# A change to a kernel

A Trainium2 kernel in raw Bass. Each change is traced through the code before it is run; then its result is given, and at the end why.

## The inputs

From the reference program:

~~~python
D_MODEL = 1024
BATCH = 1
SEQ = 512
DEPTH = 1
CHUNK = 64
QBLK = 128
N_MIXERS = 4
N_MEM = 256
ATT_HEADS = 16
ATT_HD = D_MODEL // ATT_HEADS
ML_HEADS = 4
ML_DK = D_MODEL // 2 // ML_HEADS
ML_DV = D_MODEL // ML_HEADS
GLA_HEADS = 4
GLA_DK = D_MODEL // 2 // GLA_HEADS
GLA_DV = D_MODEL // GLA_HEADS
GLA_RANK = 16
GLA_TAU = 16.0
XA_HEADS = 4
XA_HD = D_MODEL // XA_HEADS
D_FF = 2816
CONV_W = 3
DN_ALPHA = (2.0 * DEPTH) ** 0.25
DN_BETA = (8.0 * DEPTH) ** -0.25
LN_EPS = 1e-5
RMS_EPS = 1e-6
FOX_F_BIAS = 2.0
ML_F_BIAS = 3.0
SB_IN = 3 * D_MODEL
FOX_IN = 3 * D_MODEL + ATT_HEADS
ML_WIDTHS = [ML_HEADS * ML_DK, ML_HEADS * ML_DK, ML_HEADS * ML_DV, ML_HEADS * ML_DV, ML_HEADS, ML_HEADS]
GLA_WIDTHS = [GLA_HEADS * GLA_DK, GLA_HEADS * GLA_DK, GLA_HEADS * GLA_DV, GLA_HEADS * GLA_DV, GLA_RANK]
F32 = jnp.float32
HEAD_A = 64
N_HEADS_A = 8
C_A = N_HEADS_A * HEAD_A
R_DECAY = 64
R_ICLR = 64
R_VRES = 32
GN_EPS = HEAD_A * 1e-5
C_B = 512
C_C = 512
N_POOL_GROUPS = 4
def setup_inputs(seed=0):
    out = dict(first_inputs(seed))
    for name, value in second_inputs(seed + 1).items():
        if name != "x":
            out[name + "_2"] = value
    return out
def setup_inputs(seed=0):
    import zlib
    import numpy as np
    out = dict(_drawn_inputs(seed))
    spreads = {}
    factors = {'ffn_conv_b': 4.148,
     'rwkv_w_up_2': 28.766,
     'rwkv_a0_2': 4.333,
     'rwkv_k_k_2': 13.595,
     'rwkv_gn_b_2': 7.606,
     'rwkv_k_a_2': 2.693}
    for name, (base, spread) in spreads.items():
        noise = np.random.default_rng([zlib.crc32(name.encode()), seed]).standard_normal(out[name].shape)
        drawn = base * np.exp(spread * noise) if base else spread * noise
        out[name] = __import__('jax').numpy.asarray(drawn.astype(out[name].dtype))
    for name, factor in factors.items():
        out[name] = (out[name] * factor).astype(out[name].dtype)
    return out
~~~

## The kernel

This version passes the check below. Parts that the changes do not touch are left out, as marked.

~~~python
import numpy as np
from contextlib import ExitStack
import concourse.bass as bass
from concourse import mybir
F32 = mybir.dt.float32
F32R = mybir.dt.float32r
ALU = mybir.AluOpType
ACT = mybir.ActivationFunctionType
P = 128
SEQ = 512
MEM = 256
D = 1024
KB = D // P
HD_A = 64
PAIRS = D // P
XA_HEADS = 4
D_FF = 2816
FFB = D_FF // P
NS = SEQ // P
# ... lines 20 to 25 left out
DECAY = -float(np.exp(-0.5))
# ... lines 27 to 38 left out
DOWN_UNITS = 3
# ... lines 40 to 58 left out
    V0[_name] = _v
    _v += _n
VEC = _v
# ... lines 62 to 68 stand in the diff
    C0[_name] = _c
    _c += _n
CONST = _c
# ... lines 72 to 79 stand in the diff
OUT_PLACE = PE_TILES + POOL_TILES + DVE_TILES
def build_block(nc, w, xT, memT, vec, const, small, pool_count, outT):
    ctx = ExitStack()
    with ctx:
        def sem(name):
            return ctx.enter_context(nc.semaphore(name))
        def at(name, shape, kb, dt=F32):
            assert -2 * RING <= kb and BASE + int(kb * 1024) + 4 * int(np.prod(shape[1:])) <= nc.sbuf_usable_end, name
            return nc.alloc_sbuf_tensor_at(name, shape, dt, offset=BASE + int(kb * 1024))
# ... lines 89 to 92 left out
        H = at("H", [P, KB, SEQ], 32)
        x_hi = at("x_hi", [P, KB, SEQ], 48, F32R)
        x_lo = at("x_lo", [P, KB, SEQ], 64, F32R)
# ... lines 96 to 105 stand in the diff
        sqv = at("sqv", [P, 2, SEQ], 109.5)
        rstd = at("rstd", [P, SEQ], 113.5)
        zero = at("zero", [P, SEQ], 113.5)
        A0 = 115.5
# ... lines 110 to 125 left out
        vT_sb = at("vT_sb", [P, SEQ], A0 + 52)
        v_sb = at("v_sb", [P, NS, P], A0 + 54)
        q_hi = at("q_hi", [P, SEQ], A0 + 89, F32R)
        q_lo = at("q_lo", [P, SEQ], A0 + 91, F32R)
# ... lines 130 to 140 stand in the diff
        mv_lo = at("mv_lo", [P, MEM // P, D], A0 + 40, F32R)
        pT_lo = at("pT_lo", [P, 2, MEM // P, SEQ], A0 + 89, F32R)
        mk_hi = at("mk_hi", [P, KB, MEM], A0 + 81, F32R)
# ... lines 144 to 161 left out
        extra_lo = [at(f"extra_lo{j}", [P, UNIT], kb, F32R) for j, kb in enumerate(EXTRA_AT)]
        extra_stage = [at(f"extra_stage{j}", [P, UNIT], kb) for j, kb in enumerate(EXTRA_AT)]
        extra_hi = [at(f"extra_hi{j}", [P, UNIT], kb + 4, F32R) for j, kb in enumerate(EXTRA_AT)]
# ... lines 165 to 216 left out
        t_hi = [at(f"t_hi{n}", [P, QB, HS], hi, F32R) for n, (hi, lo) in enumerate(T_AT)]
        t_lo = [at(f"t_lo{n}", [P, QB, HS], lo, F32R) for n, (hi, lo) in enumerate(T_AT)]
        t_val = [at(f"t_val{n}", [P, QB, HS], lo) for n, (hi, lo) in enumerate(T_AT)]
        S_AT = (A0 + 88, 24, 28, A0 + 92)
        s_hi = [at(f"s_hi{n}", [P, UNIT // 2], kb, F32R) for n, kb in enumerate(S_AT)]
        s_lo = [at(f"s_lo{n}", [P, UNIT // 2], kb + 2, F32R) for n, kb in enumerate(S_AT)]
        s_val = [at(f"s_val{n}", [P, UNIT // 2], kb + 2) for n, kb in enumerate(S_AT)]
# ... lines 224 to 226 left out
        ps = ctx.enter_context(nc.psum_tensor("ps", [P, 8, 512], F32))
# ... lines 228 to 230 left out
        def LORA_BANK(part, j):
            return 4 + 2 * (j % 2) + part
        def SIG_MADE(part, j):
            return 4 * (j // 2) + 2 * part + j % 2 + 1
# ... lines 235 to 238 left out
        def scores(h):
            return ps[:, 2 + 3 * h:5 + 3 * h, :].rearrange("p b n -> p (b n)")
        def C(name, n=P):
            return con[:, C0[name]:C0[name] + n]
        def V(name, j=0):
            return vcol[:, bass.ds(V0[name] + j, 1)]
        ident = C("ident")
# ... lines 246 to 265 left out
        def xo_cols(n):
            half = XO_PARTS[n][1]
            return slice(0, SEQ) if half is None else HALF[half]
# ... lines 269 to 274 left out
        con_in = sem("con_in")
        mem_in = [sem(f"mem_in{a}") for a in range(2)]
        whi_made = sem("whi_made")
# ... lines 278 to 284 stand in the diff
        m_split = sem("m_split")
        mv_turned = sem("mv_turned")
# ... lines 287 to 294 left out
        CREDIT = 2
# ... lines 296 to 306 left out
        BEFORE = {s: {n: sum(list(c.values())[:k]) for k, n in enumerate(c)} for s, c in EACH.items()}
        NORMS = {"wo": 0, "xo": 1, "down": 2}
# ... lines 309 to 320 left out
        h_made = sem("h_made")
        xhi_made = sem("xhi_made")
# ... lines 323 to 333 stand in the diff
        sb_pv = sem("sb_pv")
        sb_ohi = sem("sb_ohi")
# ... lines 336 to 435 left out
        link_s = sem("link")
        block = ctx.enter_context(nc.Block())
        @block.sync
        def _(sp):
# ... lines 440 to 444 left out
            sp.dma_start(con[:], const[:, 0:C0["levels"]]).then_inc(con_in, 16)
# ... lines 446 to 500 left out
        def _(pe):
            pe.sem_inc(unit_done, CREDIT)
            def product(out, u, slot, hi, lo, ready=None, blocks=8, k0=0, last_k=None, done=True, between=None):
                pe.wait_ge(wlo_made, 2 * u + 1)
                for k in range(blocks):
                    if k == 4:
                        pe.wait_ge(wlo_made, 2 * u + 2)
                    if between is not None and k in between:
                        between[k]()
                    if ready is not None:
                        pe.wait_ge(*ready(k))
                    if slot is None:
# ... lines 513 to 516 left out
                    end = k0 + k == (blocks - 1 if last_k is None else last_k)
                    pe.matmul(out, wl, hi(k), start=first, stop=False)
                    pe.matmul(out, wh, lo(k), start=False, stop=False)
                    mm = pe.matmul(out, wh, hi(k), start=False, stop=end)
                if done:
                    mm.then_inc(unit_done, 1)
            def two_products(u, hi, lo, hi_ready, lo_ready, order=None, ahead=None, turn=0):
# ... lines 524 to 534 left out
                for at_n, (n, k) in enumerate(order):
                    b, slot = (u + n + turn) % 2, (u + n) % RING
                    if ahead is not None and at_n in ahead:
# ... lines 538 to 589 left out
            def mem_product(u, bank, at=MEM, between=None):
                product(ps[:, bank, at:at + MEM], u, u % RING, lambda k: m_hi[:, k, :], lambda k: m_lo[:, k, :], between=between)
            def turn_mem_v(n, bank):
                pe.wait_ge(evac, V_UNITS[n] + 1 + CREDIT)
# ... lines 594 to 602 stand in the diff
                    for h in range(2):
                        mm = pe.matmul(ps[64 * h:64 * h + 64, bank, SEQ - n:SEQ], v_sb[:, i, 64 * h:64 * h + 64],
                                       soft[h][:, o:o + n], start=(i == 0), stop=(i == NS - 1), skip_group_check=True)
                mm.then_inc(sb_pv, 1)
            def both_scores(g):
                pe.wait_ge(evac, PAIR_UNIT[g] + CREDIT)
                if 1 <= g <= V_PAIRS:
                    pe.wait_ge(mv_taken, 2 * g - 1 + CREDIT)
# ... lines 611 to 646 stand in the diff
                    mm = pe.transpose(ps[:, 0, i * P:(i + 1) * P], vT_sb[:, i * P:(i + 1) * P], ident)
                mm.then_inc(sb_vturn, 1)
            def pair(g):
                u = PAIR_UNIT[g]
                both_scores(g)
                product(ps[:, 0, :], u, u % RING, x_rows, x_rows_lo)
# ... lines 653 to 675 stand in the diff
                    mem_product(u + 4, 7)
                if g == 0:
                    pe.wait_ge(mv_taken, 1 + CREDIT)
                    mem_product(u + 5, 4)
                if g < PAIRS - 2:
                    pe.wait_ge(evac, u + 3 + CREDIT)
                pv(g)
            for g in range(PAIRS - 1):
                pair(g)
            last = PAIRS - 1
            both_scores(last)
            product(ps[:, 0, :], U0["wo"] - 1, (U0["wo"] - 1) % RING, x_rows, x_rows_lo)
            def wo_sums():
                for n, (made, key, src) in enumerate(((acc_made, "acc_made", "acc"), (acc2_made, "acc2_made", "acc2"))):
                    pe.wait_ge(made, KB + BEFORE[key]["wo"])
                    pe.matmul(ps[:, 2 + n, :], C("mean"), norm_tile("wo", src)[:], start=True, stop=True).then_inc(sums_done, 1)
            def tiles(n, hi, lo, hi_ready, lo_ready, order=None, ahead=None, evacuated=True):
                if evacuated:
# ... lines 694 to 701 left out
            def last_halves(hi, lo):
# ... lines 703 to 717 left out
                for half in range(2):
                    if half:
                        pe.wait_ge(evac, KB + 1 + (EV0["out"] + CREDIT))
                    for n, k in enumerate(PE_TILES):
                        pe.matmul(ps[:, ADD_BANK[half][n], HALF[0]], ident, H[:, k, HALF[half]], start=True, stop=False)
                    for n, k in enumerate(PE_TILES):
                        pe.wait_ge(fin0_s, KB // 2 * half + k // 2 + 1)
                        pe.matmul(ps[:, ADD_BANK[half][n], HALF[0]], ident, Y[:, k, HALF[half]], start=False, stop=True).then_inc(sums_done, 1)
            def half_sums(half):
                o = ps[:, SUM_BANK[half], HALF[0]]
                pe.wait_ge(acc2_made, KB + BEFORE["acc2_made"]["out"])
                pe.matmul(o, C("mean"), acc2[:, HALF[half]], start=True, stop=False)
                pe.wait_ge(sq_made, KB + half + BEFORE["sq_made"]["out"])
                pe.matmul(o, C("mean"), sqv[:, (KB - 1) % 2, HALF[half]], start=False, stop=True).then_inc(sums_done, 1)
            def tile(n, t, hi, lo, between=None):
# ... lines 733 to 739 left out
                product(ps[:, bank, :], u, u % RING, hi, lo, between=between)
            def o_rows(k):
                return o_hi[:, k, :]
            def o_rows_lo(k):
                return o_lo[:, k, :]
# ... lines 745 to 752 stand in the diff
                if h >= 1:
                    pe.wait_ge(xa_exp, NS * h)
                pe.wait_ge(evac, EV0["xq"] + CREDIT + 2 * h + 2)
                pe.wait_ge(xa_split, XA_KEYS[h])
                for n, (q, k) in enumerate(((xq_hi, mk_hi), (xq_hi, mk_lo), (xq_lo, mk_hi))):
                    if n == 2:
                        pe.wait_ge(xa_split, XA_KEYS[h] + 2)
                    for t in range(NS):
                        for d in range(2):
                            mm = pe.matmul(ps[:, 2 + t // 2, (t % 2) * MEM:(t % 2 + 1) * MEM],
                                           q[:, 2 * h + d, t * P:(t + 1) * P], k[:, 2 * h + d, :],
                                           start=(n == 0 and d == 0 and t % 2 == 0), stop=(n == 2 and d == 1), skip_group_check=True)
                mm.then_inc(xa_scored, 1)
            def xa_turn(h):
# ... lines 767 to 769 left out
                for m in range(MEM // P):
                    for t in range(NS):
                        mm = pe.transpose(ps[:, 4 + m, t * P:(t + 1) * P], prob[:, h % 2, t, m * P:(m + 1) * P], ident)
                    mm.then_inc(xa_turned, 1)
            def xa_values(h):
# ... lines 775 to 778 left out
                for d in range(2):
                    cols = slice((2 * h + d) * P, (2 * h + d + 1) * P)
                    for n, (v, p) in enumerate(((mv_lo, pT_hi), (mv_hi, pT_hi), (mv_hi, pT_lo))):
# ... lines 782 to 801 left out
            def xo_sums(half, parts=range(2)):
                for n in parts:
                    made, src, bank = ((acc_made, acc, XO_MEAN[half]), (acc2_made, acc2, XO_VAR[half]))[n]
                    pe.wait_ge(made, BEFORE["acc_made" if n == 0 else "acc2_made"]["xo"] + 8 + 2 * half)
                    pe.matmul(ps[:, bank, HALF[half]], C("mean"), src[:, HALF[half]], start=True, stop=True).then_inc(sums_done, 1)
            def xo_half(t, half, between):
                u, o = U0["xo"] + t, ps[:, XO_BANK[half][t], HALF[half]]
                for k in range(KB):
                    if not half and k % 4 == 0:
                        pe.wait_ge(wlo_made, 2 * u + 1 + k // 4)
                    if k in between:
                        between[k]()
# ... lines 814 to 877 left out
            def down_tile(t, u, bank, first=False, between=None):
                for c in range(DOWN_UNITS):
                    product(ps[:, bank, :], u + c, (u + c) % RING,
# ... lines 881 to 883 left out
                            between=between if c == DOWN_UNITS - 1 else None)
# ... lines 885 to 892 left out
            def joint_sums():
                for n, (at_n, src) in enumerate(((MU, acc), (VAR, acc2), (GB, acc5), (GY, acc4), (ROOT2, acc3))):
                    pe.wait_ge(acc_made, acc_done(KB - 1, (0, 2, 1, 3, 4)[n]))
                    pe.matmul(joint_place(0, at_n), C("mean"), src[:, HALF[0]], start=True, stop=True).then_inc(sums_done, 1)
            def joint_early():
                for at_n, src in ((MU, acc), (VAR, acc2), (GB, acc5), (GY, acc4), (ROOT2, acc3)):
                    pe.matmul(joint_place(1, at_n), C("mean"), src[:, HALF[1]], start=at_n in (MU, GB, GY), stop=False,
                              skip_group_check=True)
            def joint_late(src, table):
                for at_n, m in table:
                    pe.matmul(joint_place(1, at_n), m, src, start=False, stop=True, skip_group_check=True).then_inc(sums_done, 1)
# ... lines 904 to 928 left out
            pe.matmul(ps[:, 2, 0:3 * KB], C("mean"), gcol[:, 0:3, :].rearrange("p a n -> p (a n)"), start=True, stop=True).then_inc(sums_done, 1)
# ... lines 930 to 1079 left out
            def state_product(c):
                pe.wait_ge(ch_sa_s, c + 1)
                for j in range(CA):
                    for n in range(2):
                        for r in range(2):
                            h = 2 * j + r
                            with_b = sa[:, h * HD_A:(h + 1) * HD_A]
                            mm = pe.matmul(ps[half(r), 4, j * HD_A:(j + 1) * HD_A], tok[:, n, j, half(r)],
                                           tok[:, 2, j, half(r)] if n else with_b, start=(n == 0), stop=(n == 1),
                                           skip_group_check=True)
                mm.then_inc(ch_smm_s, 1)
            def y_product(c):
                pe.wait_ge(ch_sa_s, c + 1)
                for n in range(0 if c else 1, 3):
                    for h in (range(8) if n else (0, 1, 4, 5, 2, 3, 6, 7)):
# ... lines 1095 to 1101 left out
                        else:
                            mm = pe.matmul(o, tok[:, 2, j, r], M[c % 2][:, h, 1, :], start=False, stop=True,
                                           skip_group_check=True)
# ... lines 1105 to 1252 left out
            def seventh(out, wh, wl, hi, lo, start=False):
                for k in range(QB):
                    cols = slice(k * P, (k + 1) * P)
                    pe.matmul(out, wl[:, cols], hi(k), start=start and k == 0, stop=False, skip_group_check=True)
                    pe.matmul(out, wh[:, cols], lo(k), start=False, stop=False, skip_group_check=True)
                    mm = pe.matmul(out, wh[:, cols], hi(k), start=False, stop=(k == QB - 1), skip_group_check=True)
# ... lines 1259 to 1326 left out
                    step(i, m, U0["branch"] + 3 * m, i)
            tiles("out", lambda k: mg_hi[:, k, :], lambda k: mg_lo[:, k, :], lambda k: (mg_hi_made_s, k + 1),
# ... lines 1329 to 1335 stand in the diff
                    act.wait_ge(extra_in[EXTRA.index(b) % EXTRA_PLACES], 16 * (EXTRA.index(b) // EXTRA_PLACES + 1))
                else:
                    beside = len([u for u in EXTRA if u < b and u % RING == b % RING])
                    act.wait_ge(landed[b % RING], 16 * (step // RING) * i + 16 * (b // RING + 1 - beside))
                for part in parts:
                    cols = slice(part * UNIT // 2, (part + 1) * UNIT // 2)
                    act.activation(unit_hi(b)[:, cols], unit_stage(b)[:, cols], ACT.Copy).then_inc(whi_made, 1)
            def take(dst, bank, n, width=SEQ, scale=1.0):
                act.wait_ge(unit_done, n)
                act.activation(dst, ps[:, bank, 0:width], ACT.Copy, scale=scale).then_inc(evac, 1)
            split_hi(0)
            for k in range(KB):
                if k == 2:
# ... lines 1349 to 1360 stand in the diff
            split_hi(3)
            act.wait_ge(params_in, 16)
            def take_mem(u, bank, at=MEM):
# ... lines 1364 to 1402 stand in the diff
                if g < PAIRS - 2:
                    split_hi(u + 5)
                take(k_hi[:], 0, u + CREDIT + 4)
                if g < PAIRS - 2:
# ... lines 1407 to 1412 left out
            def outputs(g, bank):
                act.wait_ge(sb_pv, g + 1)
# ... lines 1415 to 1420 stand in the diff
                act.wait_ge(y_made, k + (1 + CREDIT + BEFORE["y_made"][n]))
                act.wait_ge(acc2_made, max(k - 1, 0) + BEFORE["acc2_made"][n])
# ... lines 1423 to 1430 left out
            def statistics(n, both=True):
# ... lines 1432 to 1435 left out
                act.activation(norm_tile(n, "rstd")[:], norm_tile(n, "rstd")[:], ACT.Ln).then_inc(ln_made, 1)
                act.wait_ge(ln_made, 1 + BEFORE["ln_made"][n])
                act.activation(ps[:, 3, :], norm_tile(n, "rstd")[:], ACT.Exp, scale=-0.5).then_inc(rstd_made, 1)
                if both:
                    split_hi(U0["xq"] + 1 if n == "wo" else U0[n] + UNITS_OF[n] - 1 + AHEAD)
            def scale_shift(n):
                v = KB * NORMS[n]
                with act.Fori(0, KB) as k:
                    act.wait_ge(normed, k + 1 + BEFORE["normed"][n])
                    shift = V("ln_b", v + k)
                    act.activation(x_hi[:, k, :], Y[:, k, :], ACT.Identity, bias=shift).then_inc(xhi_made, 1)
                    act.activation(H[:, k, :], Y[:, k, :], ACT.Identity, bias=shift).then_inc(h_made, 1)
# ... lines 1448 to 1453 left out
            def xa_soft(h):
# ... lines 1455 to 1457 left out
                for t in range(NS):
                    act.activation(prob[:, h % 2, t, :], ps[:, 2 + t // 2, (t % 2) * MEM:(t % 2 + 1) * MEM], ACT.Exp,
                                   bias=soft_max[:, h, t:t + 1], scale=float(D // XA_HEADS) ** -0.5,
# ... lines 1461 to 1471 left out
            for h in range(XA_HEADS):
                for d in range(2):
# ... lines 1474 to 1476 left out
                    take(xq_hi[:, 2 * h + d, :], u % 2, u + CREDIT + 1)
# ... lines 1478 to 1492 left out
            def xo_root(half):
                cols = HALF[half]
                act.wait_ge(var_made, half + 1 + BEFORE["var_made"]["xo"])
                act.activation(rstd[:, cols], rstd[:, cols], ACT.Ln).then_inc(ln_made, 1)
                act.wait_ge(ln_made, half + 1 + BEFORE["ln_made"]["xo"])
                act.activation(ps[:, XO_VAR[half], cols], rstd[:, cols], ACT.Exp, scale=-0.5).then_inc(rstd_made, 1)
            def xo_shift(half, k):
                cols, shift = HALF[half], V("ln_b", KB * NORMS["xo"] + k)
                act.wait_ge(normed, KB * half + k + 1 + BEFORE["normed"]["xo"])
                act.activation(x_hi[:, k, cols], Y[:, k, cols], ACT.Identity, bias=shift).then_inc(xhi_made, 1)
                act.activation(H[:, k, cols], Y[:, k, cols], ACT.Identity, bias=shift).then_inc(h_made, 1)
# ... lines 1504 to 1525 left out
            def ff_taken(t, i=0):
# ... lines 1527 to 1529 left out
                act.activation(conv[:, t % UP_BANKS, :], ps[:, t % UP_BANKS, :], ACT.Identity,
                               scale=V("ffn_conv", (4 + t % 2) * FFB + p),
                               bias=V("ffn_conv_b", (t % 2) * FFB + p)).then_inc(evac, 1)
# ... lines 1533 to 1574 left out
            def joint_root(half, n, place):
                at_n = 2 * half + n + 1
                act.wait_ge(var_made, at_n + BEFORE["var_made"]["down"])
                act.activation(rstd[:, HALF[half]], rstd[:, HALF[half]], ACT.Ln).then_inc(ln_made, 1)
                act.wait_ge(ln_made, at_n + BEFORE["ln_made"]["down"])
                act.activation(joint_place(half, place), rstd[:, HALF[half]], ACT.Exp, scale=-0.5).then_inc(rstd_made, 1)
            def h_made_of(half, k):
                act.wait_ge(normed, KB * half + k + 1 + BEFORE["normed"]["down"])
                act.activation(H[:, k, HALF[half]], Y[:, k, HALF[half]], ACT.Identity,
                               bias=V("ln_b", KB * NORMS["down"] + k)).then_inc(h_made, 1)
# ... lines 1585 to 1619 left out
            def scaled(t):
# ... lines 1621 to 1623 left out
                act.activation(dst, ps[:, SHIFT_BANK[t], :], ACT.Identity, scale=omm[:, (t - 1) % 17:(t - 1) % 17 + 1]).then_inc(evac, 1)
# ... lines 1625 to 1633 left out
            for q in range(2):
                for part, (dst, bias) in enumerate(((rw_ld, "w0"), (rw_a, "a0"))):
                    for j in (2 * q, 2 * q + 1):
                        act.wait_ge(rw_lora_mm_s, j + 1)
                        act.activation(dst[:, j, :], ps[:, LORA_BANK(part, j), :], ACT.Sigmoid, bias=V(bias, j)).then_inc(rw_sig_s, 1)
# ... lines 1639 to 1641 left out
            def key_scaled(j):
                act.wait_ge(rw_shifted_s, 5 + j + 1)
                act.activation(rw_n[:, j, :], rw_k[:, j, :], ACT.Square, scale=V("k_k", j)).then_inc(rw_kk_s, 1)
                act.activation(rw_kk[:, j, :], rw_k[:, j, :], ACT.Identity, scale=V("k_k", j)).then_inc(rw_kk_s, 1)
# ... lines 1646 to 1649 left out
            for j in range(CA):
                act.wait_ge(rw_sig_s, SIG_MADE(1, j))
                act.activation(rw_f[:, j, :], rw_a[:, j, :], ACT.Identity, bias=oka[:, j:j + 1],
                               scale=V("k_a", j)).then_inc(rw_f_s, 1)
            split_hi(U0["rwkv"] + 9)
            act.wait_ge(rw_lc_s, 1)
            act.activation(rw_e[:], rw_L[:], ACT.Exp, scale=-DECAY).then_inc(rw_e_s, 1)
# ... lines 1657 to 1660 left out
            act.activation(rw_L[:], rw_L[:], ACT.Exp, scale=DECAY).then_inc(rw_e_s, 1)
# ... lines 1662 to 1665 left out
            act.activation(rw_ld[:], rw_ld[:], ACT.Exp, scale=DECAY).then_inc(rw_e_s, 1)
            act.activation(gfac[:], gfac[:], ACT.Exp, scale=DECAY).then_inc(rw_e_s, 1)
# ... lines 1668 to 1671 left out
            act.activation(rw_n[64:128, 1::2, :], ps[0:64, 5:8:2, :], ACT.Ln, bias=tiny[0:64]).then_inc(rw_sqrt_s, 1)
            act.wait_ge(rw_sqrt_s, 1)
            act.activation(rw_n[:], rw_n[:], ACT.Exp, scale=-0.5).then_inc(rw_sqrt_s, 1)
# ... lines 1675 to 1800 left out
            for j in range(CA):
                act.activation(rw_L[:, j, :], rw_L[:, j, :], ACT.Identity, bias=V("gn_b", j)).then_inc(gn_act_s, 1)
            act.wait_ge(gn_mm_s, 1)
            act.activation(g_mu[:], ps[:, 4:8, :], ACT.Copy, scale=1.0 / HD_A).then_inc(gn_act_s, 1)
# ... lines 1805 to 1809 left out
            act.activation(g_rs[:], g_rs[:], ACT.Ln).then_inc(gn_act_s, 1)
            act.wait_ge(gn_act_s, CA + 4)
            act.activation(g_rs[:], g_rs[:], ACT.Exp, scale=-0.5).then_inc(gn_act_s, 1)
# ... lines 1813 to 1865 left out
            def gate(m, p, d):
                act.wait_ge(st_out_s, 2 * p + d + 3)
                g = gates[:, 2 * (m % 2) + d, :]
                act.activation(g, g, ACT.Sigmoid).then_inc(evac, 1)
            def first_step():
                b = U0["branch"]
                for d in range(2):
                    act.wait_ge(br_taken_s, d + 1)
                    act.wait_ge(unit_done, b + d + CREDIT + 1)
                    act.activation(gates[:, d, :], ps[:, b % 2 if d == 0 else 1 - b % 2, :], ACT.Sigmoid).then_inc(evac, 1)
# ... lines 1876 to 1928 left out
            for j in range(KB - 1):
# ... lines 1930 to 1933 left out
                act.activation(Y[:, j, :], ps[:, OUT_BANK(j), :], ACT.Identity, scale=V("post", j)).then_inc(evac, 1)
                if j and b + AHEAD < UNITS:
                    split_hi(b + AHEAD)
            last = U0["out"] + KB - 1
            act.wait_ge(acc2_made, KB - 1 + BEFORE["acc2_made"]["out"])
            for half in range(2):
                if half:
                    act.wait_ge(unit_done, last + CREDIT + 1)
# ... lines 1942 to 1945 left out
                act.activation(Y[:, KB - 1, cols], o, ACT.Identity, scale=V("post", KB - 1)).then_inc(evac, 1)
                act.wait_ge(var_made, half + 1 + BEFORE["var_made"]["out"])
                act.activation(rstd[:, cols], rstd[:, cols], ACT.Ln).then_inc(ln_made, 1)
                act.wait_ge(ln_made, half + 1 + BEFORE["ln_made"]["out"])
                act.activation(ps[:, SUM_BANK[half], HALF[0]], rstd[:, cols], ACT.Exp, scale=-0.5).then_inc(rstd_made, 1)
# ... lines 1951 to 1957 left out
        def _(pool):
            def split_lo(b, i=0, step=0, parts=range(2)):
                for part in parts:
                    cols = slice(part * UNIT // 2, (part + 1) * UNIT // 2)
                    pool.wait_ge(whi_made, 2 * step * i + (2 * b + part + 1))
# ... lines 1963 to 2113 left out
            def pair_lo(p, n):
                u, part, after = ((0, 0, 3), (1, 1, 1), (0, 1, 4), (1, 0, 2))[n]
                b = U0["branch"] + 3 * p
                slot, cols = (b + u) % RING, slice(part * UNIT // 2, (part + 1) * UNIT // 2)
# ... lines 2118 to 2149 left out
            for half in range(2):
                for n, k in enumerate(POOL_TILES):
# ... lines 2152 to 2154 left out
        def _(dve):
            dve.sem_inc(mv_taken, CREDIT)
            chain = [0]
            def link(ins):
                chain[0] += 1
                ins.then_inc(link_s, 1)
                dve.wait_ge(link_s, chain[0])
            dve.memset(zero[:], 0.0).then_inc(zero_made, 1)
            for a, (k0, k1) in enumerate(X_PIECES):
# ... lines 2164 to 2170 left out
            for a in range(2):
                at_a = slice(4 * a, 4 * a + 4)
                dve.wait_ge(mem_in[a], 16)
# ... lines 2174 to 2203 stand in the diff
                    mem_v_taken(2 * g, 4)
                if g < PAIRS - 1:
# ... lines 2206 to 2210 left out
            for g in range(PAIRS - 1):
                pair(g)
            pair(PAIRS - 1, 2)
# ... lines 2214 to 2247 left out
            def scale(n, k):
# ... lines 2249 to 2251 left out
            def norm(n):
# ... lines 2253 to 2261 left out
                for k in range(KB):
                    scale(n, k)
# ... lines 2264 to 2418 left out
                ins = dve.tensor_scalar(mean_g[:, n, :], C("mean"), gcol[:, c, KB - 1:KB], None, ALU.mult)
# ... lines 2420 to 2529 left out
            for j in range(CA):
                dve.wait_ge(rw_sig_s, SIG_MADE(0, j))
                dve.tensor_tensor_scan(rw_L[:, j, :], scan_keep[:], rw_ld[:, j, :], 0.0, ALU.mult, ALU.add).then_inc(link_s, 1)
            shift(5)
            chain[0] += CA
            dve.wait_ge(link_s, chain[0])
# ... lines 2536 to 2789 left out
def lay_out(i):
# ... lines 2791 to 2793 left out
    f = lambda a: np.asarray(a)
    sb = in_tiles(f(i["sb_win"])[0])
    sb = np.stack([sb[0:8], sb[8:16], sb[16:24]], 1).reshape(24, P, UNIT)
    up = in_tiles(f(i["ffn_up"])[0])
    up = np.stack([up[:FFB], up[FFB:]], 1).reshape(2 * FFB, P, UNIT)
    down = in_tiles(f(i["ffn_down"])[0])
    down = np.concatenate([down, np.zeros((KB, P, 2 * P), down.dtype)], 2)
# ... lines 2801 to 2803 left out
    rw = np.concatenate([rw[16:], rw[:16]])
# ... lines 2805 to 2807 left out
    br = np.stack([in_tiles(b) for b in f(i["w_branch_2"])[0]])
    br = br.reshape(3, 4, 2, P, 512).transpose(0, 1, 3, 2, 4).reshape(3, 4, 1, P, UNIT)
    br = np.concatenate([ga, br], 2).reshape(36, P, UNIT)
    first = np.zeros((UNITS_OF["sb"], P, UNIT), np.float32)
# ... lines 2812 to 2815 left out
    w = np.concatenate([first, in_tiles(f(i["mix_wo"])[0]), wkv[early:KB], in_tiles(f(i["xa_wq"])[0]),
# ... lines 2817 to 2819 left out
    vec = np.concatenate([col(i[n]) for n in (
# ... lines 2821 to 2824 left out
    small = np.concatenate([np.concatenate([f(i["rwkv_w_up_2"])[0], f(i["rwkv_a_up_2"])[0]]),
                            f(i["pool_w_2"])[0].transpose(1, 0, 2).reshape(P, 512)], 1)
    r, c = np.arange(P)[:, None], np.arange(P)[None]
    f32 = np.float32
# ... lines 2829 to 2835 stand in the diff
    count = np.stack([1.0 / np.minimum(t + 1, n) for n in POOL_WINDOWS]).astype(f32)
    count = np.ascontiguousarray(np.broadcast_to(count, (P, 4, SEQ)))
    act = lambda a: a.reshape(a.shape[0], KB, P).transpose(2, 1, 0)
    out = dict(w=w, xT=act(f(i["x"])[0]), memT=act(f(i["mem"])[0]), vec=vec, const=const, small=small, pool_count=count)
    return {k: np.ascontiguousarray(v) for k, v in out.items()}
# ... lines 2841 to 2853 left out
~~~

## The check

Each version is built for the chip and then run in the instruction-level simulator with its race detector on. The run must end, and the outputs must be finite and agree with the reference within bounds. A version can fail by a data race, a semaphore race, a deadlock, NaN or inf, wrong values, a read of memory that it has not written, or a refusal by the build. The simulator fills memory that was never written with NaN and refuses most reads of bytes that still belong to an earlier tile.

## Change 1, to the kernel above

~~~diff
--- before.py
+++ after.py
@@ -62,7 +62,7 @@
 LEVELS = [1, 2, 4, 8, 16, 32]
 NL = len(LEVELS) - 1
 HB = 64
-CONST_WIDTHS = [("ident", P), ("mean", P), ("heads", P), ("suffix", P), ("all", P), ("never", P), ("strict", P),
+CONST_WIDTHS = [("ident", P), ("mean", P), ("heads", P), ("strict", P),
                 ("levels", (len(LEVELS) + 1) * HB), ("scan", SEQ)]
 C0, _c = {}, 0
 for _name, _n in CONST_WIDTHS:
@@ -72,8 +72,7 @@
 POOL_WINDOWS = (2, 4, 8, 16)
 REGION = {0: (0, 512), 3: (512, 128), 1: (640, 384), 2: (1024, 256)}
 SCORES = 1280
-DIAGONALS = [(0, P), (REGION[3][0], 2 * P), (REGION[2][0], P)]
-LATER0, LATER = REGION[1][0], 5 * P
+QUERIES = {3: (0, 512), 2: (512, 384), 0: (896, 128), 1: (1024, 256)}
 QB = KB // 2
 HS = SEQ // 2
 PE_TILES, POOL_TILES, DVE_TILES = (1, 3, 5), (0, 2, 4), (6, 7)
@@ -96,10 +95,7 @@
         Y = at("Y", [P, KB, SEQ], 80)
         con = at("con", [P, C0["levels"]], 96)
         vcol = at("vcol", [P, VEC], 99.5)
-        suffix = at("suffix", [P, P], 24, F32R)
-        every = at("every", [P, P], 24.5, F32R)
-        never = at("never", [P, 2, P], 25, F32R)
-        ident_r = at("ident_r", [P, P], 31, F32R)
+        self_one = at("self_one", [P, SEQ], 24)
         tmp = at("tmp", [P, 2, SEQ], 101.5)
         acc = at("acc", [P, SEQ], 105.5)
         acc2 = at("acc2", [P, SEQ], 107.5)
@@ -130,11 +126,8 @@
         k_hi = at("k_hi", [P, SEQ], A0 + 50, F32R)
         k_lo = at("k_lo", [P, SEQ], A0 + 93, F32R)
         soft = [at(f"soft{h}", [P, SCORES], 80 + 5 * h) for h in range(2)]
-        keep = at("keep", [P, SCORES], 90)
-        later_hi = [at("later_hi0", [P, LATER], 26, F32R), at("later_hi1", [P, LATER], A0 + 56, F32R)]
-        later_lo = [at("later_lo0", [P, LATER], 28.5, F32R), at("later_lo1", [P, LATER], A0 + 58.5, F32R)]
-        keep_hi = [at(f"keep_hi{h}", [P, SCORES], A0 + 61 + 5 * h, F32R) for h in range(2)]
-        keep_lo = [at(f"keep_lo{h}", [P, SCORES], A0 + 71 + 5 * h, F32R) for h in range(2)]
+        sig = [at(f"sig{h}", [P, SCORES], A0 + 61 + 5 * h) for h in range(2)]
+        share = [at(f"share{h}", [P, SCORES], A0 + 71 + 5 * h) for h in range(2)]
         xq_hi = at("xq_hi", [P, KB, SEQ], A0 + 48, F32R)
         xq_lo = at("xq_lo", [P, KB, SEQ], 80, F32R)
         mv_hi = at("mv_hi", [P, MEM // P, D], 101.5, F32R)
@@ -278,7 +271,6 @@
         wlo_made = sem("wlo_made")
         unit_done = sem("unit_done")
         evac = sem("evac")
-        mask_made = sem("mask_made")
         x_split = sem("x_split")
         x_cast = sem("x_cast")
         zero_made = sem("zero_made")
@@ -323,11 +315,10 @@
         x_ready = sem("x_ready")
         x_scaled = sem("x_scaled")
         sb_scored = sem("sb_scored")
-        sb_ln = sem("sb_ln")
-        sb_klo = sem("sb_klo")
-        sb_llo = sem("sb_llo")
-        sb_summed = sem("sb_summed")
+        sb_sig = sem("sb_sig")
         sb_w = sem("sb_w")
+        sb_turned = sem("sb_turned")
+        sb_soft = sem("sb_soft")
         sb_qk_lo = sem("sb_qk_lo")
         sb_vturn = sem("sb_vturn")
         sb_v = sem("sb_v")
@@ -594,9 +585,9 @@
                 for t in range(MEM // P):
                     mm = pe.transpose(ps[:, bank, MEM + t * P:MEM + (t + 1) * P], mem_vT[:, n % 2, t * P:(t + 1) * P], ident)
                 mm.then_inc(mv_turned, 1)
-            pe.wait_ge(mask_made, 5)
+            pe.wait_ge(con_in, 16)
             def pv(g, bank=1):
-                pe.wait_ge(sb_w, 2 * g + 2)
+                pe.wait_ge(sb_soft, 2 * g + 2)
                 pe.wait_ge(sb_v, g + 1)
                 for i in range(NS):
                     o, n = REGION[i]
@@ -611,36 +602,21 @@
                 for part, (k, q) in enumerate(((k_hi, q_hi), (k_hi, q_lo), (k_lo, q_hi)) if g else ((k_sb, q_sb),)):
                     if part == 1:
                         pe.wait_ge(sb_qk_lo, 2 * g)
-                    for i in (0, 1, 3, 2):
-                        o, n = REGION[i]
+                    for i in (3, 2, 0, 1):
+                        o, n = QUERIES[i]
                         for h in range(2):
-                            pe.matmul(scores(h)[:, o:o + n], k[64 * h:64 * h + 64, i * P:(i + 1) * P],
-                                      q[64 * h:64 * h + 64, SEQ - n:SEQ], start=(part == 0 and i != 3), stop=False,
-                                      skip_group_check=True)
-                for h in range(2):
-                    for o, n in DIAGONALS:
-                        mm = pe.matmul(scores(h)[:, o:o + n], ident_r[:], never[:].rearrange("p a n -> p (a n)")[:, 0:n],
-                                       start=False, stop=False, skip_group_check=True)
-                    mm.then_inc(sb_scored, 1)
-            def own_sums(g, h):
-                pe.wait_ge(sb_klo, 2 * g + (h + 1))
-                for o, n in ((0, 512), (512, 512), (1024, 256)):
-                    for part in (keep_hi, keep_lo):
-                        pe.matmul(scores(h)[:, o:o + n], suffix[:], part[h][:, o:o + n], start=False, stop=False,
-                                  skip_group_check=True)
-                o, n = REGION[2]
-                for part in (keep_hi, keep_lo):
-                    pe.matmul(scores(h)[:, o + P:o + n], every[:], part[h][:, REGION[3][0]:REGION[3][0] + P],
-                              start=False, stop=(part is keep_lo), skip_group_check=True)
-            def later_sums(g, h):
-                pe.wait_ge(sb_llo, 2 * g + (h + 1))
-                for i in (1, 0):
-                    o, n = REGION[i]
-                    ro, rn = REGION[i + 1]
-                    for part in (later_hi, later_lo):
-                        mm = pe.matmul(scores(h)[:, o + P:o + n], every[:], part[h][:, ro - LATER0:ro - LATER0 + rn],
-                                       start=False, stop=(part is later_lo), skip_group_check=True)
-                mm.then_inc(sb_summed, 1)
+                            mm = pe.matmul(scores(h)[:, o:o + n], q[64 * h:64 * h + 64, i * P:(i + 1) * P],
+                                           k[64 * h:64 * h + 64, 0:n], start=(part == 0 and i != 0),
+                                           stop=(part == (2 if g else 0)), skip_group_check=True)
+                            if part == (2 if g else 0) and i == 1:
+                                mm.then_inc(sb_scored, 1)
+            def turn_shares(g, h):
+                for n, i in enumerate((3, 2, 0, 1)):
+                    pe.wait_ge(sb_w, 4 * (2 * g + h) + (4 if n > 1 else n + 1))
+                    for j in range(i + 1):
+                        to, of = REGION[j][0] + (i - j) * P, QUERIES[i][0] + j * P
+                        mm = pe.transpose(scores(h)[:, to:to + P], share[h][:, of:of + P], ident)
+                mm.then_inc(sb_turned, 1)
             def turn_v(g):
                 pe.wait_ge(evac, PAIR_UNIT[g] + 1 + CREDIT)
                 for i in range(NS):
@@ -653,23 +629,20 @@
                 if g:
                     pe.wait_ge(sb_o, g)
                 product(ps[:, 1, :], u + 1, (u + 1) % RING, x_rows, x_rows_lo)
-                own_sums(g, 0)
-                later_sums(g, 0)
+                turn_shares(g, 0)
                 turn_v(g)
                 if g == 0:
                     pe.wait_ge(m_split, 2)
                 pe.wait_ge(evac, u + 2 + CREDIT)
                 mem_product(u + 2, 1, 0)
-                own_sums(g, 1)
                 def turns():
-                    pe.wait_ge(sb_w, 2 * g + 2)
                     if 1 <= g <= V_PAIRS:
                         turn_mem_v(2 * g - 1, 7)
                     if g < V_PAIRS:
                         turn_mem_v(2 * g, 4)
                 pe.wait_ge(sb_v, g + 1)
                 product(ps[:, 0, :], u + 3, (u + 3) % RING, x_rows, x_rows_lo,
-                        between={5: lambda: later_sums(g, 1), 7: turns})
+                        between={3: lambda: turn_shares(g, 1), 7: turns})
                 if 1 <= g <= V_PAIRS:
                     pe.wait_ge(mv_taken, 2 * g + CREDIT)
                 if g < PAIRS - 2:
@@ -745,8 +718,8 @@
             pe.wait_ge(sb_o, last)
             tiles("wo", o_rows, o_rows_lo, lambda k: (sb_o, k + 1), lambda k: (sb_o, k + 1),
                   [(n, k) for n in range(2) for k in range(7)] + [(0, 7), (1, 7)],
-                  {2: lambda: turn_v(last), 4: lambda: (own_sums(last, 0), later_sums(last, 0)), 7: lambda: pe.wait_ge(sb_v, PAIRS),
-                   9: lambda: own_sums(last, 1), 10: lambda: later_sums(last, 1), 12: lambda: pv(last, 2)}, evacuated=False)
+                  {2: lambda: turn_v(last), 4: lambda: turn_shares(last, 0), 7: lambda: pe.wait_ge(sb_v, PAIRS),
+                   10: lambda: turn_shares(last, 1), 13: lambda: pv(last, 2)}, evacuated=False)
             mem_product(U0["mem"], 4, between={4: wo_sums})
             mem_product(U0["mem"] + 1, 5)
             def xa_scores(h):
@@ -1329,7 +1302,7 @@
                   lambda k: (mg_ready_s, k + 1))
         @block.scalar
         def _(act):
-            act.preload_act_table_set("natural_log_exp_and_others")
+            act.preload_act_table_set("sigmoid_and_others")
             act.sem_inc(evac, CREDIT)
             def split_hi(b, i=0, step=0, parts=range(2)):
                 if b in EXTRA:
@@ -1349,12 +1322,6 @@
                     split_hi(1)
                 act.wait_ge(x_in[[k0 <= k < k1 for k0, k1 in X_PIECES].index(True)], 16)
                 act.activation(x_hi[:, k, :], H[:, k, :], ACT.Copy).then_inc(x_cast, 1)
-            act.wait_ge(con_in, 16)
-            act.activation(suffix[:], C("suffix"), ACT.Copy).then_inc(mask_made, 1)
-            act.activation(every[:], C("all"), ACT.Copy).then_inc(mask_made, 1)
-            act.activation(ident_r[:], ident, ACT.Copy).then_inc(mask_made, 1)
-            act.activation(never[:, 0, :], C("never"), ACT.Copy).then_inc(mask_made, 1)
-            act.activation(never[:, 1, :], C("never"), ACT.Copy).then_inc(mask_made, 1)
             split_hi(2)
             take(q_sb[:], 1, CREDIT + 1, scale=float(HD_A) ** -0.5)
             take(k_sb[:], 0, CREDIT + 2)
@@ -1364,39 +1331,35 @@
                 act.wait_ge(unit_done, u + CREDIT + 1)
                 dst = mem_k[:, K_UNITS.index(u), :] if u in K_UNITS else mem_vT[:, V_UNITS.index(u) % 2, :]
                 act.activation(dst, ps[:, bank, at:at + MEM], ACT.Copy).then_inc(evac, 1)
+            def turned_taken(g, h):
+                if g:
+                    act.wait_ge(sb_pv, g)
+                act.wait_ge(sb_turned, 2 * g + h + 1)
+                act.activation(soft[h][:], scores(h)[:, 0:SCORES], ACT.Copy).then_inc(sb_soft, 1)
             def pair(g):
                 u, last = PAIR_UNIT[g], g == PAIRS - 1
                 for h in range(2):
                     act.wait_ge(sb_scored, 2 * g + (h + 1))
-                    if g:
-                        act.wait_ge(sb_pv, g)
-                    if last and h:
-                        split_hi(u + 2)
-                        act.wait_ge(sb_vturn, g)
-                        take(vT_sb[:], 0, u + CREDIT + 1)
-                    act.activation(soft[h][:], scores(h)[:, 0:SCORES], ACT.Abs).then_inc(sb_ln, 1)
-                    act.wait_ge(sb_ln, 3 * (2 * g + h) + 1)
-                    act.activation(soft[h][:], soft[h][:], ACT.Exp, scale=-1.0).then_inc(sb_ln, 1)
-                    act.wait_ge(sb_ln, 3 * (2 * g + h) + 2)
-                    act.activation(soft[h][:], soft[h][:], ACT.Ln, bias=1.0).then_inc(sb_ln, 1)
+                    z = scores(h)[:, 0:SCORES]
+                    act.activation(sig[h][:], z, ACT.Sigmoid).then_inc(sb_sig, 1)
+                    act.activation(z, z, ACT.Sigmoid, scale=-1.0).then_inc(sb_sig, 1)
                 if not last:
                     split_hi(u + 2)
-                if g and not last:
+                if g:
                     act.wait_ge(sb_vturn, g)
-                if not last:
-                    take(vT_sb[:], 0, u + CREDIT + 1)
+                take(vT_sb[:], 0, u + CREDIT + 1)
+                if last:
+                    split_hi(u + 2)
                 split_hi(u + 3)
                 if not last:
                     act.wait_ge(unit_done, u + CREDIT + 2)
                     act.activation(q_hi[:], ps[:, 1, :], ACT.Copy, scale=float(HD_A) ** -0.5)
                     take(q_sb[:], 1, u + CREDIT + 2, scale=float(HD_A) ** -0.5)
-                act.wait_ge(sb_summed, 2 * g + 1)
-                act.activation(soft[0][:], scores(0)[:, 0:SCORES], ACT.Exp).then_inc(sb_w, 1)
+                turned_taken(g, 0)
                 if not last:
                     take_mem(u + 2, 1, 0)
                     split_hi(u + 4)
-                act.wait_ge(sb_summed, 2 * g + 2)
-                act.activation(soft[1][:], scores(1)[:, 0:SCORES], ACT.Exp).then_inc(sb_w, 1)
+                turned_taken(g, 1)
                 if last:
                     outputs(g, 2)
                     return
@@ -1415,6 +1378,7 @@
                 act.activation(o_hi[:, g, :], ps[:, bank, :], ACT.Copy).then_inc(sb_ohi, 1)
             for g in range(PAIRS):
                 pair(g)
+            act.preload_act_table_set("natural_log_exp_and_others")
             act.dma_start(levels[:], const[:, C0["levels"]:C0["scan"]].rearrange("p (l n) -> p l n", n=HB)).then_inc(levels_in_s, 16)
             act.dma_start(scan_keep[:], const[:, C0["scan"]:CONST]).then_inc(levels_in_s, 16)
             def square_of(n, k, p):
@@ -2174,30 +2138,43 @@
                 link(dve.tensor_copy(m_hi[:, at_a, :], mem[:, at_a, :]))
                 dve.tensor_tensor(m_lo[:, at_a, :], mem[:, at_a, :], m_hi[:, at_a, :].bitcast(F32),
                                   ALU.subtract).then_inc(m_split, 1)
+            dve.wait_ge(con_in, 16)
+            link(dve.memset(self_one[:, 0:SEQ - P], 0.0))
+            link(dve.tensor_copy(self_one[:, SEQ - P:SEQ], ident))
+            for h in range(2):
+                for i in range(NS):
+                    end = sum(QUERIES[i])
+                    link(dve.memset(share[h][:, end - 1:end], 0.0))
             def v_taken(g):
                 dve.wait_ge(sb_vturn, g + 1)
                 dve.tensor_copy(v_sb[:], ps[:, 0, :].rearrange("p (t n) -> p t n", t=NS)).then_inc(sb_v, 1)
+            def kept(h, i):
+                o, n = QUERIES[i]
+                z = scores(h)[:, o:o + n][:, ::-1]
+                chain[0] += 1
+                dve.tensor_tensor_scan(z, z, self_one[:, SEQ - n:SEQ][:, ::-1], 0.0, ALU.mult, ALU.add).then_inc(link_s, 1)
+            def shares(h, i):
+                o, n = QUERIES[i]
+                dve.tensor_tensor(share[h][:, o:o + n - 1], sig[h][:, o:o + n - 1], scores(h)[:, o + 1:o + n], ALU.mult).then_inc(sb_w, 1)
             def pair(g, bank=1):
                 for h in range(2):
                     if h and g == PAIRS - 1:
                         v_taken(g)
-                    dve.wait_ge(sb_ln, 3 * (2 * g + h) + 3)
-                    link(dve.scalar_tensor_tensor(out=keep[:], in0=scores(h)[:, 0:SCORES], scalar=0.0, in1=soft[h][:],
-                                                  op0=ALU.max, op1=ALU.add))
-                    link(dve.tensor_copy(keep_hi[h][:], keep[:]))
-                    dve.tensor_tensor(keep_lo[h][:], keep[:], keep_hi[h][:].bitcast(F32), ALU.subtract).then_inc(sb_klo, 1)
-                    dve.wait_ge(sb_klo, 2 * g + (h + 1))
+                    dve.wait_ge(sb_sig, 2 * (2 * g + h) + 2)
+                    scanned = chain[0]
+                    kept(h, 3)
+                    kept(h, 2)
+                    dve.wait_ge(link_s, scanned + 1)
+                    shares(h, 3)
+                    kept(h, 0)
+                    kept(h, 1)
+                    dve.wait_ge(link_s, scanned + 2)
+                    shares(h, 2)
+                    dve.wait_ge(link_s, scanned + 4)
+                    shares(h, 0)
+                    shares(h, 1)
                     if h and g < PAIRS - 1:
                         v_taken(g)
-                    o3, o2, o1 = REGION[3][0], REGION[2][0], REGION[1][0]
-                    link(dve.tensor_tensor(keep[:, o2 + P:o2 + 2 * P], keep[:, o2 + P:o2 + 2 * P], keep[:, o3:o3 + P],
-                                           ALU.add))
-                    link(dve.tensor_tensor(keep[:, o1 + P:o1 + 3 * P], keep[:, o1 + P:o1 + 3 * P], keep[:, o2:o2 + 2 * P],
-                                           ALU.add))
-                    link(dve.tensor_copy(later_hi[h][:], keep[:, LATER0:SCORES]))
-                    dve.tensor_tensor(later_lo[h][:], keep[:, LATER0:SCORES], later_hi[h][:].bitcast(F32),
-                                      ALU.subtract).then_inc(sb_llo, 1)
-                    dve.wait_ge(sb_llo, 2 * g + (h + 1))
                 if 1 <= g <= V_PAIRS:
                     mem_v_taken(2 * g - 1, 7)
                 if g < V_PAIRS:
@@ -2829,7 +2806,7 @@
     t = np.arange(SEQ)
     const = np.concatenate([
         np.eye(P, dtype=f32), np.full((P, P), 1.0 / D, f32), (r // HD_A == c // HD_A).astype(f32),
-        -(r >= c).astype(f32), np.full((P, P), -1.0, f32), (r >= c) * f32(-2.0 ** 100), (r < c).astype(f32),
+        (r < c).astype(f32),
         *[((r % HB // b % 2 == 0) & (c[:, :HB] // b == r % HB // b + 1)).astype(f32) for b in LEVELS],
         (r % HB == c[:, :HB]).astype(f32),
         np.broadcast_to((t % CH != 0).astype(f32), (P, SEQ))], 1)
~~~

### Trace

1. The hunks, in order.
- `CONST_WIDTHS` loses suffix, all, never. `QUERIES` replaces `DIAGONALS` and `LATER`: 3 at 0..512, 2 at 512..896, 0 at 896..1024, 1 at 1024..1280.
- SBUF: `self_one` at 24. `sig` and `share` take the places of `keep_hi` and `keep_lo`.
- Semaphores: `mask_made`, `sb_ln`, `sb_klo`, `sb_llo`, `sb_summed` go. `sb_sig`, `sb_turned`, `sb_soft` come, and `sb_w` changes meaning.
- PE: `pv` waits on `sb_soft`. `both_scores` makes query rows against key columns. `turn_shares` transposes into `scores(h)`. `turns` loses its `sb_w` wait. The last pair's schedule follows.
- ACT: the table set, two Sigmoids per head, `turned_taken`.
- DVE: memsets, reversed scans `kept`, products `shares`.
- Host: `const` loses three blocks.

2. Constants. Widths are now ident, mean, heads, strict, levels, scan, and the host concatenates eye, 1/D, heads, `(r < c)`, levels, scan in that order. `con` ends at `C0["levels"]` = 512 columns, 2 KiB inside its old place. This agrees.

3. `both_scores`, group 0: one part, i in (3, 2, 0, 1). For h=0 the banks are 2, 3, 4. i=3 starts bank 2 and i=2 starts bank 3. i=0 has `start=False` in columns 384..512 of bank 3, whose bits were cleared by i=2; the Trainium skill's PSUM page says such a matmul overwrites. i=1 starts bank 4. Later groups make three parts, and only part 0 starts. `sb_scored` rises at i=1 of the last part, once per head, and matmuls complete in order. Group g gives 2g+1 and 2g+2, as ACT waits.

4. ACT Sigmoids. `sig[h]` gets sigmoid(z), then z is replaced in PSUM by sigmoid(-z). DVE waits `sb_sig >= 2 * (2 * g + h) + 2`: 2 for (0,0), 4 for (0,1), 32 for (7,1). Both Sigmoids are then complete. Could `sig` for g+1 overwrite values still being used? Scores of g+1 follow `pv(g)`, which needs `sb_soft` 2g+2, hence the transposes, hence all shares. That closes.

5. DVE arithmetic. `self_one` holds zeros in 0..384 and identity in 384..512. Reversed over n columns, the state is 0 until the diagonal, becomes 1 there, then is multiplied by sigmoid(-z) going left. `shares` multiplies `sig[c]` by the state at c+1. At or after the diagonal the state at c+1 is 0. The last column of each region is zeroed by `memset(share[h][:, end - 1:end], 0.0)`: columns 511, 895, 1023, 1279. Each scan and product has one PSUM tensor input, the scan's second input being SBUF. Legal, and everything read is written.

6. `turn_shares`, destinations by hand. `to = REGION[j][0] + (i - j) * P`. For i=3:
- j=0: 384..512, source share 0..128.
- j=1: 640+256 = 896..1024.
- j=2: 1024+128 = 1152..1280.
- j=3: 512..640.
These land in `scores(h)`, the same PSUM that DVE scans. Column 896..1024 is all of `QUERIES[0]`; 1152..1280 is the second half of `QUERIES[1]`; 512..640 is the first third of `QUERIES[2]`.

7. What must be finished before those writes? The wait is `pe.wait_ge(sb_w, 4 * (2 * g + h) + (4 if n > 1 else n + 1))`, so for n=0 and (g,h)=(0,0) it is `sb_w >= 1`. DVE's order is `kept(h, 3)`, `kept(h, 2)`, wait, `shares(h, 3)` (first `sb_w`), `kept(h, 0)`, `kept(h, 1)`, wait, `shares(h, 2)`, wait, `shares(h, 0)`, `shares(h, 1)`. At `sb_w` = 1 only region 3 is consumed. PE may then write 896..1024 while `kept(0, 0)` reads and writes it, and 1152..1280 while `kept(0, 1)` does. It may also write 512..640 before `shares(0, 2)` reads 513..895.

8. Does another wait order it? Before `turn_shares(g, 0)` PE runs `both_scores(g)`, `product` of u in bank 0, the `sb_o` wait for the previous group, and `product` of u+1 in bank 1. The printed waits are `evac`, `mv_taken` of an earlier pair, `wlo_made`, `unit_done`-style bookkeeping and `sb_o >= g`. None comes from DVE's later scans of (g,0). The weights of u+1 are prepared ahead. A few product lines are left out, but they choose the weight slot. So h=0 is open for every pair.

9. h=1 of the middle pairs. PE waits `pe.wait_ge(sb_v, g + 1)` before product u+3, and `v_taken(g)` stands after all of head 1's shares there. In that case the order is closed. For the last pair `v_taken` stands before head 1's scans, so `turn_shares(last, 1)` is again guarded only by `sb_w`, and the same overlap is open.

10. n=1 (i=2) waits for two `sb_w`. Its destinations are 256..384, 768..896 and 1024..1152. The last is `QUERIES[1]`'s first half, which `shares(h, 1)` has yet to read. n=2 and n=3 wait for all four and close.

11. Bank view: the same transposes make PE write banks 3 and 4 (h=0) while DVE accesses them. The Trainium skill's PSUM page says two engines on one bank and quadrant collide without arbitration. Different columns would not save it, and here the columns are the same.

12. `turns` without its `sb_w` wait. `mem_product(u + 4, 7)` at g=0 writes bank 7 columns 256..512, and ACT's `soft[1]` copy reads bank 7 columns 0..256. The weight wait traces back to `split_hi(u + 4)`, which ACT issues before that copy. Nothing printed orders it, so this is a second possible bank conflict. In bank 4 `turn_mem_v(2g, 4)` waits on an `evac` whose unit index is left out, so that one stays undecided.

13. Deadlock. PE's `sb_w` needs DVE, which needs `sb_sig`, which needs `sb_scored`. In the last pair `v_taken` needs `turn_v(last)`, which needs the vT take after both Sigmoids; no cycle. Each new semaphore is raised by one engine in order.

14. Weighing. Step 7's overlap is on identical PSUM bytes, unordered, in every pair at head 0. Timing may let DVE finish first, but no wait orders the accesses, so a race detector should report it ahead of wrong values. Step 12 is a weaker fault of the same kind. The forecast is a data race between the early transposes and the scans and products still using `scores(h)`.

Verdict before the run: it fails with a data race (chance of passing: 6 in 100).

### Result

The version failed with a data race.

~~~text
PsumBankConflict: PSUM bank conflict (core 0): PE WRITE(ps) and the earlier DVE READ(ps) both use PSUM bank 3, partitions 0-31, and nothing orders them: the earlier instruction is DVE instruction #26 and engine PE is only synchronized with DVE instructions through #22.
Prior Instruction I-12387 : DVE TensorTensor wait:S[link]>=16 out=[dt.float32@share0_90_set+896:[[1280, 128], [1, 127]]] in=[dt.float32@sig0_88_set+896:[[1280, 128], [1, 127]], dt.float32@ps_set+1921:[[4096, 128], [1, 127]]] op=AluOpType.mult  update:S[sb_w]++1
Current Instruction I-587 :  PE Matmult out=[dt.float32@ps_set+1920:[[4096, 128], [1, 128]]] in=[dt.float32@con_56_set:[[512, 128], [1, 128]], dt.float32@share0_90_set+128:[[1280, 128], [1, 128]]] start_tensor_calc=True stop_tensor_calc=True is_transpose=True tile_size=(128, 128) tile_position=(0, 0) 
~~~

## Trying a fix

Step 7 found it: PE's write at `ps` 1920 is column 896 of `scores(0)`, where DVE #26, `shares(0, 0)`, reads from 1921; `sb_w` covers only #22. All four products must precede any transpose. Step 12's open bank 7 needs `sb_soft` in `turns`.

~~~diff
--- before.py
+++ after.py
@@ -612,6 +612,6 @@
                                 mm.then_inc(sb_scored, 1)
             def turn_shares(g, h):
-                for n, i in enumerate((3, 2, 0, 1)):
-                    pe.wait_ge(sb_w, 4 * (2 * g + h) + (4 if n > 1 else n + 1))
+                pe.wait_ge(sb_w, 4 * (2 * g + h) + 4)
+                for i in (3, 2, 0, 1):
                     for j in range(i + 1):
                         to, of = REGION[j][0] + (i - j) * P, QUERIES[i][0] + j * P
@@ -637,4 +637,5 @@
                 mem_product(u + 2, 1, 0)
                 def turns():
+                    pe.wait_ge(sb_soft, 2 * g + 2)
                     if 1 <= g <= V_PAIRS:
                         turn_mem_v(2 * g - 1, 7)
~~~

With four products counted per head, every scan and product on `scores(h)` ends before PE overwrites it. The `sb_soft` wait puts ACT's copies before PE writes banks 4 and 7. ACT needs only `sb_turned`, raised at block 3, and units already split or landing, as the old wait did, so no cycle is expected. A race over a reused SBUF place in left-out lines, hidden until now, is the remaining risk; a pass is likely. Chance of passing: 81 in 100.

The patched version passed the check.

The run confirms that both waits pass together and close no cycle; the patched version was not run on a chip. The bank 7 wait was not tested alone. "must precede any transpose" is too wide: block 3 into block 0 writes bank 2, free at the first `sb_w`; that overlap is given up. "ACT needs only" omits `sb_pv` and `unit_done`; "already split or landing" guesses at left-out DMA lines.

## Why change 1 failed

The rule is the message's: one PSUM bank, two engines, nothing ordering them. The PSUM page of the Trainium skill adds that a TensorE write and a VectorE read colliding in a bank and quadrant return wrong data with an error. A run on a chip could go wrong whenever the two overlap, and an early transpose would also overwrite unread values (not run). Before the change, `own_sums` waited for `sb_klo`, raised after DVE had read all of `scores(h)`.

The trace in hindsight. The forecast was right. Steps 6 to 8 decided it.

Step 8 has a false item: "`unit_done`-style bookkeeping" among the PE waits. The printed PE code only increments `unit_done`. Its list also leaves out `pe.wait_ge(sb_qk_lo, 2 * g)` in `both_scores`, which comes before `sb_scored` rises and so cannot order the scans that follow it. The step's finding stands, though it relies on left-out lines in `product`.

The failing run settles head 0 of the first pair. It stopped before the last pair's head 1 (step 9) and named no transpose of the second `sb_w` step (step 10); the wait for all four products closes both.

Step 12's bank 7 conflict is likely but was never reported. Step 12 names `mem_product(u + 4, 7)` at g=0; in pairs 1 to `V_PAIRS`, `turn_mem_v(2 * g - 1, 7)` in `turns` is exposed to the same copy. In the patched version the `sb_soft` wait stands before both.

To carry over. When a wait on a partial count lets TensorE write back into a PSUM buffer that VectorE is still consuming in pieces, compute each write's destination columns and bank, and check that every piece VectorE has in that bank, in the 32-partition quadrants written, is finished at that count or is ordered with the write by another wait, as `sb_v` does in step 9.
